# A change to a kernel

A Trainium2 kernel in raw Bass. Each change is traced through the code before it is run; then its result is given, and at the end why.

## The inputs

From the reference program:

~~~python
D_MODEL = 2048
BATCH = 1
SEQ = 256
DEPTH = 2
HEAD_DIM = 128
GRID_W = 64
Q_BLOCK = 128
ROPE_THETA = 10000.0
EPS = 1e-6
A_HEADS = 4
A_KV_HEADS = 2
B_HEADS = 4
B_NOPE = 128
B_ROPE = 64
B_V = HEAD_DIM
B_Q_RANK = 384
B_KV_RANK = 256
C_HEADS = 4
C_KV_HEADS = 2
WINDOW = 128
D_HEADS = 4
D_HALF = HEAD_DIM // 2
N_BUCKETS = 32
MAX_DISTANCE = 128
N_BIAS_HEADS = C_HEADS + D_HEADS
D_FF = 4 * D_MODEL
N_MOD = 6
SPLIT_SIZES = (A_HEADS * HEAD_DIM, A_KV_HEADS * HEAD_DIM, A_KV_HEADS * HEAD_DIM,
               B_Q_RANK, B_KV_RANK, B_ROPE,
               C_HEADS * HEAD_DIM, C_KV_HEADS * HEAD_DIM, C_KV_HEADS * HEAD_DIM,
               D_HEADS * HEAD_DIM, D_HEADS * HEAD_DIM, D_HEADS * HEAD_DIM)
IN_COLS = sum(SPLIT_SIZES)
SPLIT_POINTS = tuple(int(v) for v in np.cumsum(SPLIT_SIZES)[:-1])
MIX_WIDTH = (A_HEADS + B_HEADS + C_HEADS + D_HEADS) * HEAD_DIM
kernel_name = 'hybrid_parallel_head_group_encoder'
_drawn_inputs = setup_inputs
def setup_inputs(seed: int = 0) -> dict:
    key = jax.random.key(seed)
    ks = jax.random.split(key, 21)
    def nrm(k, shape, scale):
        return jax.random.normal(k, shape, jnp.float32) * scale
    def gain(k, shape):
        return 1.0 + 0.02 * jax.random.normal(k, shape, jnp.float32)
    return {
        'x': nrm(ks[0], (BATCH, SEQ, D_MODEL), 1.0),
        'c': nrm(ks[1], (BATCH, D_MODEL), 1.0),
        'w_ada': nrm(ks[2], (DEPTH, D_MODEL, N_MOD * D_MODEL), 0.5 * D_MODEL ** -0.5),
        'b_ada': nrm(ks[3], (DEPTH, N_MOD * D_MODEL), 0.02),
        'norm1': gain(ks[4], (DEPTH, D_MODEL)),
        'w_in': nrm(ks[5], (DEPTH, D_MODEL, IN_COLS), D_MODEL ** -0.5),
        'a_q_norm': gain(ks[6], (DEPTH, HEAD_DIM)),
        'a_k_norm': gain(ks[7], (DEPTH, HEAD_DIM)),
        'b_q_norm': gain(ks[8], (DEPTH, B_Q_RANK)),
        'b_kv_norm': gain(ks[9], (DEPTH, B_KV_RANK)),
        'b_w_uq': nrm(ks[10], (DEPTH, B_Q_RANK, B_HEADS * (B_NOPE + B_ROPE)), B_Q_RANK ** -0.5),
        'b_w_ukv': nrm(ks[11], (DEPTH, B_KV_RANK, B_HEADS * (B_NOPE + B_V)), B_KV_RANK ** -0.5),
        'c_sink': nrm(ks[12], (DEPTH, C_HEADS), 1.0),
        'd_lambda': nrm(ks[13], (DEPTH, 4, D_HALF), 0.1),
        'd_sub_norm': gain(ks[14], (DEPTH, HEAD_DIM)),
        'w_out': nrm(ks[15], (DEPTH, MIX_WIDTH, D_MODEL), MIX_WIDTH ** -0.5),
        'norm2': gain(ks[16], (DEPTH, D_MODEL)),
        'w_ff1': nrm(ks[17], (DEPTH, D_MODEL, D_FF), D_MODEL ** -0.5),
        'w_ff2': nrm(ks[18], (DEPTH, D_FF, D_MODEL), D_FF ** -0.5),
        'rel_bias': nrm(ks[19], (N_BUCKETS, N_BIAS_HEADS), 0.5),
        'final_norm': gain(ks[20], (D_MODEL,)),
    }
def setup_inputs(seed=0):
    import zlib
    import numpy as np
    out = dict(_drawn_inputs(seed))
    spreads = {}
    factors = {'norm1': 8.0,
     'a_q_norm': 8.0,
     'a_k_norm': 8.0,
     'b_q_norm': 8.0,
     'b_kv_norm': 8.0,
     'b_w_uq': 2.945,
     'c_sink': 8.0,
     'd_lambda': 8.0,
     'd_sub_norm': 8.0,
     'norm2': 4.598,
     'final_norm': 2.866}
    for name, (base, spread) in spreads.items():
        noise = np.random.default_rng([zlib.crc32(name.encode()), seed]).standard_normal(out[name].shape)
        drawn = base * np.exp(spread * noise) if base else spread * noise
        out[name] = __import__('jax').numpy.asarray(drawn.astype(out[name].dtype))
    for name, factor in factors.items():
        out[name] = (out[name] * factor).astype(out[name].dtype)
    return out
~~~

## The kernel

This version passes the check below. Parts that the changes do not touch are left out, as marked.

~~~python
import math
from contextlib import ExitStack
import concourse.bass as bass
from concourse import mybir
F32 = mybir.dt.float32
F32R = mybir.dt.float32r
ALU = mybir.AluOpType
ACT = mybir.ActivationFunctionType
AX_X = mybir.AxisListType.X
P = 128
SEQ = 256
TOK = SEQ // P
D = 2048
KT = D // P
DEPTH = 2
N_MOD = 6
HD = 128
EPS = 1e-6
COLS = 512
STEPS = KT // 2
# ... lines 21 to 24 left out
GROUPS = 4
GROUP_BLOCKS = 8
GSTEPS = GROUP_BLOCKS * STEPS
R0, R1 = 0, 1
W_IN_BLOCKS = [(1024, 512, R0, 0), (1536, 192, R0, 512),
               (2752, 512, R1, 0), (3264, 512, R1, 512), (3776, 512, R1, 1024),
               (0, 512, R0, 0), (512, 512, R0, 512),
               (1728, 512, R1, 0), (2240, 512, R1, 512)]
N_IN = len(W_IN_BLOCKS)
N_OUT = D // COLS
MIX_STEPS = (N_IN + N_OUT) * STEPS
LAYER_TILES = MIX_STEPS + GROUPS * GSTEPS
W_OUT_ROWS = [4, 6, 12, 14, 0, 2, 8, 10]
B_QR, B_KVR, B_NOPE, B_ROPE = 384, 256, 128, 64
HEADS = [(g, i) for g in "BDAC" for i in range(4)]
ROW_TILE = {"A": 0, "B": 4, "C": 8, "D": 12}
SCALE = {"A": HD ** -0.5, "B": (B_NOPE + B_ROPE) ** -0.5, "C": HD ** -0.5, "D": (HD // 2) ** -0.5}
LAM_INIT = [0.8 - 0.6 * math.exp(-0.3 * l) for l in range(DEPTH)]
MASKED = -3.0e38
ADA_LAYER = N_MOD * D // COLS
ADA_FIRST = 2 * D // COLS
ADA_MIX = [(8, 12), (36, 8)]
ADA_MLP = [(20, 4), (44, 1)]
# ... lines 48 to 59 stand in the diff
    return sums
def ada_stores(at, lag):
    return {q + lag: b for q, b in ada_sums(at).items()}
def ada_loads(at, lead):
    loads = {}
    for tile in range(len(at) // 2):
        loads.setdefault(max(0, at[2 * tile] - lead), []).append(tile)
    return loads
C_IDENT, C_FLIP, C_ACOS, C_ASIN, C_SCOS, C_SSIN, C_END = 0, 128, 256, 512, 768, 896, 1024
# ... lines 69 to 81 stand in the diff
        jobs[STEPS * (b + 1)].append(("evac_in", b))
    jobs[17] += [("b_squares", 0), ("b_rstd", 0)]
    jobs[18] += [("b_scale", 0)]
    jobs[19] += [("b_t", 0)]
    for u in range(7):
# ... lines 87 to 100 stand in the diff
            if g == "D" and stage == "out":
# ... lines 102 to 114 stand in the diff
        staged = sorted((x for x in jobs[s] if x[0] in LAGS), key=lambda x: x[1])
        order[s] = [x for x in fixed if x[0] != "gate_row"] + staged + \
                   [x for x in fixed if x[0] == "gate_row"]
    return order
JOBS = make_jobs()
S0, S1, TB, OB = range(4)
UP_BANK = [S0, S1, TB, S0, S1, TB, S0]
QK_BANK = [S0, S1, TB, S0]
def banks_of(kind, arg):
# ... lines 124 to 129 left out
    if kind == "qk_t":
        return [QK_BANK[arg[1]]]
    if kind == "scores":
        return [S0, S1] if HEADS[arg][0] == "D" else [arg % 2]
    if kind in ("probs_t", "d_t", "gate_row"):
        return [TB]
    if kind in ("pv", "ada_columns"):
        return [OB]
    return []
SETUP_USES = {S0: 2, S1: 2, TB: 1, OB: 0}
FLIP_BANKS = [S0, S1, TB, S0, S1, TB, S0, S1]
class Uses:
    def __init__(self):
        self.at = {}
        n = {S0: 0, S1: 0, TB: 0, OB: 0}
        def use(key, banks):
            self.at[key] = [(b, n[b]) for b in banks]
            for b in banks:
                n[b] += 1
        use(("setup", "t"), [S0])
        use(("setup", "par"), [S1])
        use(("setup", "bias0"), [TB])
        use(("setup", "bias1"), [S1])
        for h in range(8):
            use(("setup", "flip", h), [FLIP_BANKS[h]])
        for a in range(ADA_FIRST):
            use(("ada", a), [OB])
        for l in range(DEPTH):
            for u in range(8):
# ... lines 159 to 168 stand in the diff
            for b in (S0, S1):
                n[b] += GROUPS * 4
            first, count = ADA_MLP[l]
            for b in range(GROUPS * count):
                use(("ada", first + b), [OB])
            for j in range(4):
                use(("gate2_row", l, j), [TB])
USES = Uses().at
def build(nc, a):
    ctx = ExitStack()
    with ctx:
# ... lines 180 to 183 left out
        x = sb("x", [P, TOK, D])
# ... lines 185 to 187 left out
        mid_lo = sb("mid_lo", [P, KT, SEQ], F32R)
        w_raw = sb("w_raw", [P, W_SLOTS, 2, COLS])
        w_hi = sb("w_hi", [P, S_SLOTS, 2, COLS], F32R)
        w_lo = sb("w_lo", [P, S_SLOTS, 2, COLS], F32R)
        stage = sb("stage", [P, ADA_MIX_SLOTS * 2 * COLS + 11 * SEQ])
        ada_raw = stage[:, 0:ADA_SLOTS * 2 * COLS].rearrange("p (s t n) -> p s t n", s=ADA_SLOTS, t=2)
        qk = stage[:, ADA_MIX_SLOTS * 2 * COLS:].rearrange("p (h n) -> p h n", h=11)
        proj = sb("proj", [P, 5120])
        bias = sb("bias", [P, 8, 384])
        b_up_w = sb("b_up_w", [P, 3 * 768 + 2 * 1024])
        ada_acc = sb("ada_acc", [P, 2, COLS])
        probs_all = sb("probs_all", [P, 3 * COLS])
        rope_buf = sb("rope_buf", [P, 2, 768])
        consts = sb("consts", [P, C_END])
        mods = sb("mods", [P, DEPTH, N_MOD * KT])
        par_t = sb("par_t", [P, Q_END + DEPTH * N_MOD * KT])
        gains = sb("gains", [P, DEPTH, 2, HD])
        sink = sb("sink", [P, DEPTH * 4])
        cs = sb("cs", [P, KT])
        stats = sb("stats", [P, ST_END])
# ... lines 208 to 215 left out
        region = [proj[:, 0:2048].rearrange("p (t n) -> p t n", t=TOK),
                  proj[:, 2048:5120].rearrange("p (t n) -> p t n", t=TOK)]
        gate_row = proj[:, 0:D]
        hidden = proj[:, 2048:4096].rearrange("p (q t n) -> p q t n", q=2, t=TOK)
        added = proj[:, 4096:5120].rearrange("p (t n) -> p t n", t=TOK)
# ... lines 221 to 229 left out
        probs_t = probs_all[:, 2 * COLS:].rearrange("p (t n) -> p t n", t=TOK)
# ... lines 231 to 256 left out
        w_used = sem("w_used")
        act_evac = sem("act_evac")
# ... lines 259 to 276 left out
        a_squares = sem("a_squares")
        a_ready = sem("a_ready")
# ... lines 279 to 285 left out
        head_lo = sem("head_lo")
# ... lines 287 to 296 left out
        def evac_of(l, i):
            if i < N_IN:
                return act_evac, ACT_EVACS * l + 2 * (i + 1)
            if i < N_IN + N_OUT:
                return dve_evac, DVE_EVACS * l + 2 * (i - N_IN + 1)
            return ff_evac_of(l, 0, i - N_IN - N_OUT)
# ... lines 303 to 312 left out
        def value_of(h):
            g, i = HEADS[h]
            if g == "B":
                return b_v[:, :, HD * i:HD * (i + 1)]
            if g == "D":
                return region[R1][:, :, 1024 + HD * i:1024 + HD * (i + 1)]
            first = {"A": 768, "C": 768}[g] + HD * (i // 2)
            return region[R0 if g == "A" else R1][:, :, first:first + HD]
        def ada_use(blk):
            return USES["ada", blk][0][1]
        def ada_slot(where, tile):
            return tile % ADA_PHASES[where][2]
        ADA_PHASES = {}
        landed = [0] * ADA_SLOTS
        for where, first, count, slots in [("setup", 0, ADA_FIRST, ADA_SLOTS)] + [
                phase for l in range(DEPTH) for phase in (
                    (f"mix{l}", *ADA_MIX[l], ADA_MIX_SLOTS),
                    (f"mlp{l}", ADA_MLP[l][0], GROUPS * ADA_MLP[l][1], ADA_SLOTS))]:
            ADA_PHASES[where] = (first, list(landed), slots)
            for slot in range(slots):
                landed[slot] += 16 * count * STEPS // slots
        def ada_landed_count(where, blk, tile):
            first, before, slots = ADA_PHASES[where]
            per = 16 * STEPS // slots
            return blk * per + (before[tile % slots] - first * per + 16 * (tile // slots + 1))
        def last_ada_before(k):
            return ada_use([7, 19, 31, 43][k]) + 1
        block = ctx.enter_context(nc.Block())
        @block.sync
        def _(sp):
            def load_w(l, n, source, width=COLS, slot=None):
                total = LAYER_TILES * l + n
                if not (isinstance(total, int) and total < W_SLOTS):
                    sp.wait_ge(w_hi_ready, total - W_SLOTS + 1)
                    sp.wait_ge(w_lo_ready, total - W_SLOTS + 1)
                sp.dma_start(w_raw[:, slot, :, 0:width], source).then_inc(w_landed[slot], 16)
            def mix_tile(l, n):
                b, s = divmod(n, STEPS)
                if b < N_IN:
                    c0, width = W_IN_BLOCKS[b][0:2]
                    w = a["w_in"][l].rearrange("(t p) n -> p t n", p=P)
# ... lines 354 to 360 stand in the diff
                n = MIX_STEPS + g * GSTEPS + q
                if i < 4:
                    w = a["w_ff1"][l].rearrange("(t p) n -> p t n", p=P)
                    source = w[:, 2 * s:2 * s + 2, bass.ds(g * (4 * COLS) + i * COLS, COLS)]
                else:
                    w = a["w_ff2"][l].rearrange("(t p) n -> p t n", p=P)
                    source = w[:, bass.ds(g * KT + 2 * s, 2), COLS * (i - 4):COLS * (i - 3)]
                load_w(l, n, source, COLS, q % W_SLOTS)
            def load_ada(where, blk, j, l, tile):
                slot = ada_slot(where, tile)
                first, _, slots = ADA_PHASES[where]
                if isinstance(blk, int) and blk and blk == first and tile < ADA_MIX_SLOTS:
                    slots = ADA_MIX_SLOTS
                if not (isinstance(blk, int) and blk == 0 and tile < slots):
                    sp.wait_ge(ada_acc_done, blk * (2 * STEPS) + 2 * (tile - slots + 1))
                w = a["w_ada"][l].rearrange("(p t) n -> p t n", t=KT)
                sp.dma_start(ada_raw[:, slot], w[:, 2 * tile:2 * tile + 2, bass.ds(j * COLS, COLS)]
                             ).then_inc(ada_landed[slot], 16)
            sp.dma_start(cs[:, :], a["c"][0].rearrange("(p t) -> p t", t=KT)).then_inc(c_landed, 16)
            for b in range(ADA_FIRST):
                for s in range(STEPS):
# ... lines 382 to 387 left out
            def mlp_group(l, g, last):
                first, count = ADA_MLP[l]
                loads = ada_loads(ADA_MLP_AT[l], 1)
                for q in range(GSTEPS):
                    for tile in loads.get(q, ()):
                        i, s = divmod(tile, STEPS)
                        blk = g * count + (first + i)
                        al = 0 if isinstance(blk, int) and blk < ADA_LAYER else 1
                        if isinstance(blk, int) and blk == ADA_MLP[l][0] and s == ADA_MIX_SLOTS:
                            for b, k in USES[l, "scores", 15]:
                                sp.wait_ge(full[b], k + 1)
                        load_ada(f"mlp{l}", blk, g * count + (first + i - ADA_LAYER * al), al, s)
                    if q + W_SLOTS < GSTEPS:
                        ff_tile(l, g, q + W_SLOTS)
                    elif not last:
# ... lines 403 to 431 left out
            for t in range(TOK):
                sp.wait_ge(x_new, 16 * DEPTH + t + 1)
# ... lines 434 to 436 left out
        def _(act):
            chain = [0]
            def link(ins):
                chain[0] += 1
                ins.then_inc(act_prev, 1)
                act.wait_ge(act_prev, chain[0])
            def split(l, n, slot_n, width=COLS):
                total = LAYER_TILES * l + n
                act.wait_ge(w_landed[slot_n % W_SLOTS], landed_count(l, n, slot_n))
                if not (isinstance(total, int) and total < S_SLOTS):
                    act.wait_ge(w_used, total - S_SLOTS + 1)
# ... lines 448 to 525 left out
            def job(l, kind, arg):
                if kind == "evac_in":
                    c0, width, r, d0 = W_IN_BLOCKS[arg]
                    act.wait_ge(w_used, LAYER_TILES * l + STEPS * (arg + 1))
# ... lines 530 to 534 left out
                    if arg == 5:
                        b, k = USES[l, "pv", 3][0]
                        act.wait_ge(full[b], k + 1)
                    if arg == 7:
                        b, k = USES[l, "pv", 7][0]
                        act.wait_ge(full[b], k + 1)
                    for t in range(TOK):
                        act.activation(region[r][:, t, d0:d0 + width],
                                       mm[2 * (arg % 2) + t][:, 0:width], ACT.Copy
                                       ).then_inc(act_evac, 1)
                elif kind == "b_scale":
                    act.wait_ge(b_rstd, l + 1)
                    for t in range(TOK):
                        for i, (c, w) in enumerate(((0, B_QR), (B_QR, B_KVR))):
                            act.activation(region[R0][:, t, c:c + w], region[R0][:, t, c:c + w],
                                           ACT.Copy, scale=stats[:, ST_B + 2 * i + t:ST_B + 2 * i + t + 1]
                                           ).then_inc(b_scaled, 1)
                elif kind == "b_up":
                    b, k = USES[l, "b_up", arg][0]
                    act.wait_ge(full[b], k + 1)
                    if arg == 2:
                        if l:
                            act.wait_ge(a_ready, l)
                        act.activation(rope_buf[:, 0, :].rearrange("p (t h n) -> p t h n", t=2, h=6)[:, :, 0:4],
                                       bank[b][:, :].rearrange("p (t h n) -> p t h n", t=2, h=4),
                                       ACT.Copy).then_inc(read[b], 1)
                    else:
# ... lines 562 to 566 left out
                        if arg == 0:
                            act.wait_ge(ada_acc_done, 16 * ADA_MIX[l][0])
                        if arg == 5:
                            act.wait_ge(rope_done, 2 * l + 1)
                        act.activation(dst, src, ACT.Copy).then_inc(read[b], 1)
                elif kind == "b_rope_t":
                    for i, (b, k) in enumerate(USES[l, "b_rope_t", 0]):
                        act.wait_ge(full[b], k + 1)
                        if i == 0:
                            act.activation(qk[:, 8:10], bank[b][:, :].rearrange("p (h n) -> p h n", h=2),
                                           ACT.Copy).then_inc(read[b], 1)
# ... lines 578 to 587 stand in the diff
                elif kind == "qk_t":
                    g, i = arg
                    b, k = USES[l, "qk_t", arg][0]
                    act.wait_ge(full[b], k + 1)
                    act.activation(qk[:, 2 * i:2 * i + 2], bank[b][:, :].rearrange("p (h n) -> p h n", h=2),
                                   ACT.Copy).then_inc(read[b], 1)
                elif kind == "exp":
                    h, (g, i) = arg, HEADS[arg]
                    act.wait_ge(nmax_ready, 16 * l + h + 1)
                    maps = range(2) if g == "D" else [h % 2]
                    if g in "AB" and h >= 2:
                        b, k = USES[l, "probs_t", h - 2 if g == "B" or h > 9 else 7][0]
                        act.wait_ge(full[b], k + 1)
                    for n, m in enumerate(maps):
# ... lines 602 to 611 left out
                    if g == "C":
                        act.activation(head_stat(h, 12, 2), head_stat(h, 14, 2), ACT.Exp
                                       ).then_inc(exp_ready, 1)
                elif kind == "probs_t":
                    b, k = USES[l, "probs_t", arg][0]
                    act.wait_ge(full[b], k + 1)
                    if arg or l:
                        pb, pk = USES[l, "pv", arg - 1][0] if arg else USES[l - 1, "pv", 15][0]
                        act.wait_ge(full[pb], pk + 1)
                    act.activation(probs_t, bank[b][:, :].rearrange("p (t n) -> p t n", t=TOK),
                                   ACT.Copy).then_inc(read[b], 1)
                elif kind == "out":
                    g, i = HEADS[arg]
                    b, k = USES[l, "pv", arg][0]
                    act.wait_ge(full[b], k + 1)
                    act.activation(mid_hi[:, ROW_TILE[g] + i, :], bank[b][:, 0:SEQ], ACT.Copy
# ... lines 628 to 646 left out
                elif kind == "d_t":
# ... lines 648 to 650 left out
                    act.activation(mid_hi[:, ROW_TILE["D"] + i, :], d_f32, ACT.Copy).then_inc(head_hi, 1)
# ... lines 652 to 663 left out
            def mlp_group(l, g, base, final=False):
                last = final and l + 1 == DEPTH
                for q in range(GSTEPS + 1):
# ... lines 667 to 669 left out
                    if s == 0 and 1 <= i <= 4:
                        act.wait_ge(w_used, base + LAYER_TILES * l + STEPS * i)
                        for t in range(TOK):
                            act.activation(hidden[:, (i - 1) % 2, t, :],
                                           mm[2 * ((N_IN + N_OUT + i - 1) % 2) + t][:, :], ACT.Relu
                                           ).then_inc(act_evac, 1)
                    if s == 1 and 1 <= i <= 4:
                        for t in range(TOK):
                            hid = hidden[:, (i - 1) % 2, t, :]
                            act.wait_ge(act_evac, ff_evac_of(l, g, i - 1)[1] - 1 + t)
# ... lines 680 to 711 left out
        def _(dve):
            chain = [0]
            def link(ins):
                chain[0] += 1
                ins.then_inc(dve_prev, 1)
                dve.wait_ge(dve_prev, chain[0])
# ... lines 718 to 720 left out
            def split(l, n, slot_n, width=COLS):
                dve.wait_ge(w_hi_ready, LAYER_TILES * l + n + 1)
# ... lines 723 to 726 left out
            def ada_op(where, blk, i, o, reduced):
# ... lines 728 to 733 left out
                if o == 0:
                    if reduced is not None:
                        dve.wait_ge(full[OB], reduced)
# ... lines 737 to 742 left out
            def ada_store(k, l, j4):
                dve.wait_ge(full[OB], k + 1)
                dve.tensor_tensor(mods[:, l, bass.ds(j4, 4)], bank[OB][:, 0:4],
                                  par_t[:, bass.ds(j4 + (Q_END + 96 * l), 4)], ALU.add).then_inc(read[OB], 1)
# ... lines 747 to 773 left out
            def norm(k):
# ... lines 775 to 779 left out
                dve.wait_ge(read[OB], i)
                q = (Q_NORM1, Q_NORM2)[second] + KT * l
                scale = mods[:, l, KT * (3 * second + 1):KT * (3 * second + 2)]
                dve.scalar_tensor_tensor(out=coef[:, :], in0=scale, scalar=1.0, in1=par_t[:, q:q + KT],
                                         op0=ALU.add, op1=ALU.mult).then_inc(coef_ready, 1)
                dve.wait_ge(coef_ready, k + 1)
                def lo(u):
                    j, t = divmod(u, TOK)
                    dve.wait_ge(in_hi_ready, 8 * k + u + 1)
                    at = (slice(None), slice(4 * j, 4 * j + 4), slice(P * t, P * (t + 1)))
                    dve.tensor_tensor(in_lo[at], h_f32[:, u % 2, :].rearrange("p (k n) -> p k n", k=4),
                                      in_hi[at].bitcast(F32), ALU.subtract).then_inc(in_lo_ready, 1)
                for u in range(8):
# ... lines 793 to 797 left out
                    dve.tensor_tensor(h_f32[:, u % 2, :].rearrange("p (k n) -> p k n", k=4),
                                      bank[b][:, :].rearrange("p (k n) -> p k n", k=4),
                                      coef[:, 4 * j:4 * j + 4].unsqueeze(2).broadcast_to([P, 4, P]),
                                      ALU.mult).then_inc(read[b], 1)
# ... lines 802 to 804 left out
            def job(l, kind, arg):
                if kind == "b_squares":
                    dve.wait_ge(act_evac, evac_of(l, 1)[1])
                    if l:
                        dve.wait_ge(a_ready, l)
# ... lines 810 to 830 left out
                elif kind == "rowmax":
# ... lines 832 to 862 left out
                    else:
                        k = 2 * len(maps)
                        dve.tensor_scalar(nm[:, 0:k], mx[:, 0:k], -SCALE[g] if g in "AB" else -1.0, None,
                                          ALU.mult).then_inc(nmax_ready, 1)
                elif kind == "normalise":
# ... lines 868 to 877 left out
                    k = 4 if g == "D" else 2
                    link(dve.reciprocal(total[:, 0:k], total[:, 0:k]))
                    if g == "D":
                        link(dve.tensor_scalar(total[:, 2:4], total[:, 2:4], lam[:, 12 + l:13 + l], None,
                                               ALU.mult))
                        for t in range(TOK):
                            mark(dve.tensor_scalar(probs[:, 0, t, :], probs[:, 0, t, :], total[:, t:t + 1],
                                                   None, ALU.mult))
                        dve.wait_ge(dve_prev, chain[0])
                        for t in range(TOK):
                            ins = dve.scalar_tensor_tensor(out=probs[:, 0, t, :], in0=probs[:, 1, t, :],
                                                           scalar=total[:, 2 + t:3 + t], in1=probs[:, 0, t, :],
                                                           op0=ALU.mult, op1=ALU.add)
                    else:
                        for t in range(TOK):
                            ins = dve.tensor_scalar(probs[:, h % 2, t, :], probs[:, h % 2, t, :],
                                                    total[:, t:t + 1], None, ALU.mult)
                    ins.then_inc(probs_ready, 1)
                elif kind == "out":
                    g, i = HEADS[arg]
                    b, k = USES[l, "pv", arg][0]
                    dve.wait_ge(head_hi, 16 * l + arg + 1)
                    r = ROW_TILE[g] + i
                    dve.tensor_tensor(mid_lo[:, r, :], bank[b][:, 0:SEQ], mid_hi[:, r, :].bitcast(F32),
                                      ALU.subtract).then_inc(read[b], 1)
                elif kind == "d_t":
# ... lines 904 to 906 left out
                    if i:
                        dve.wait_ge(head_lo, 4 * l + i)
                    dve.tensor_scalar(d_f32, bank[b][:, 0:SEQ], par_t[:, Q_DSUB + l:Q_DSUB + l + 1],
                                      1.0 - LAM_INIT[l], ALU.mult, ALU.mult).then_inc(read[b], 1)
                    dve.wait_ge(head_hi, 16 * l + arg + 1)
                    r = ROW_TILE["D"] + i
                    dve.tensor_tensor(mid_lo[:, r, :], d_f32, mid_hi[:, r, :].bitcast(F32), ALU.subtract
                                      ).then_inc(head_lo, 1)
                elif kind == "update_x":
                    update_x(l, *arg)
            def update_x(l, j, k):
                chunk = slice(COLS * j, COLS * (j + 1))
# ... lines 919 to 925 stand in the diff
                    if j:
                        dve.wait_ge(x_new, x_events(l, False, j - 1) - 1 + t)
                    dve.tensor_tensor(added[:, t, :], mm[2 * ((N_IN + j) % 2) + t][:, :],
                                      gate_row[:, chunk], ALU.mult).then_inc(dve_evac, 1)
                else:
                    dve.wait_ge(dve_evac, DVE_EVACS * l + 2 * j + 1 + t)
                    dve.tensor_tensor(x[:, t, chunk], x[:, t, chunk], added[:, t, :], ALU.add
                                      ).then_inc(x_new, 1)
            def add_products(l, g, base, j, t):
                chunk = slice(COLS * j, COLS * (j + 1))
                i = 4 + j
                product = mm[2 * ((N_IN + N_OUT + i) % 2) + t][:, :]
                if t == 0:
                    dve.wait_ge(w_used, base + LAYER_TILES * l + STEPS * (i + 1))
# ... lines 940 to 949 left out
            def gate_sum(l, j, t):
                chunk = slice(COLS * j, COLS * (j + 1))
# ... lines 952 to 954 left out
                ins = dve.tensor_tensor(y[t][:, chunk], y[t][:, chunk], bank[b][:, :], ALU.mult)
# ... lines 956 to 960 left out
            def add_sum(l, j, t):
                chunk = slice(COLS * j, COLS * (j + 1))
# ... lines 963 to 970 left out
            def mlp_group(l, g, base, final=False):
                last = final and l + 1 == DEPTH
                first, count = ADA_MLP[l]
                at = ADA_MLP_AT[l]
                stores = ada_stores(at, 2)
                for q in range(GSTEPS + 1):
# ... lines 977 to 979 left out
                    if s in (3, 4) and 1 <= i <= 4:
# ... lines 981 to 983 left out
                        dve.tensor_tensor(mid_lo[:, r:r + 2, :],
# ... lines 985 to 1000 left out
                    for o in range(len(at)):
                        if at[o] == q:
                            b = o // KT
                            blk = g * count + (first + b)
                            k = g * count + (ada_use(first) + b)
                            early = isinstance(g, int) and g == 0 and b < 2
                            reduced = ada_use(first - 1) + 1 if early else k if count == 1 else k - 1
                            ada_op(f"mlp{l}", blk, b, o % KT, reduced)
                    if q in stores:
                        b = stores[q]
                        blk = g * count + (first + b)
                        al = 0 if isinstance(blk, int) and blk < ADA_LAYER else 1
                        ada_store(g * count + (ada_use(first) + b), al,
                                  (g * count + (first + b - ADA_LAYER * al)) * 4)
            split(0, 0, 0)
            split(0, 1, 1)
            for l in range(DEPTH):
                norm(2 * l)
                first, count = ADA_MIX[l]
                at = ADA_MIX_AT[l]
                stores = mix_sums(l)
                for n in range(MIX_STEPS + 1):
# ... lines 1023 to 1037 stand in the diff
                    mlp_group(l, g, MIX_STEPS + g * GSTEPS)
                mlp_group(l, GROUPS - 1, MIX_STEPS + (GROUPS - 1) * GSTEPS, True)
            dve.wait_ge(x_squared, 8 * (2 * DEPTH + 1))
            dve.tensor_reduce(stats[:, ST_END - 4:ST_END - 2], sq_sum[:, :, :], AX_X, ALU.add
                              ).then_inc(sq_summed, 1)
            dve.wait_ge(rstd_ready, 2 * DEPTH + 1)
            dve.wait_ge(up_w_landed, 16 * (2 * DEPTH + 1))
            for t in range(TOK):
                dve.scalar_tensor_tensor(out=x[:, t, :], in0=x[:, t, :], scalar=rstd[:, t:t + 1],
                                         in1=final_gain, op0=ALU.mult, op1=ALU.mult).then_inc(x_new, 1)
        @block.gpsimd
        def _(pool):
            chain = [0]
            def link(ins):
                chain[0] += 1
                ins.then_inc(pool_prev, 1)
                pool.wait_ge(pool_prev, chain[0])
            def root(out, src, n, inverse_count):
                link(pool.tensor_scalar(src, src, inverse_count, EPS, ALU.mult, ALU.add))
                return pool.tensor_tensor(out, src, halves[:, 0:n], ALU.pow)
            def norm_root(k):
                pool.wait_ge(sq_summed, k + 2)
                s = stats[:, ST_END - 4:ST_END - 2]
                root(rstd[:, :], s, TOK, 1.0 / D).then_inc(rstd_ready, 1)
# ... lines 1062 to 1065 left out
            link(pool.affine_select(out=c_bias, in_=c_bias, compare_op=ALU.is_ge, fill=MASKED, base=0,
# ... lines 1067 to 1069 left out
            def norm(k):
                norm_root(k)
                l, second = divmod(k, 2)
                for u in range(8):
# ... lines 1074 to 1078 left out
                    pool.tensor_tensor(h, h, shift.unsqueeze(2).broadcast_to([P, 4, P]), ALU.add
                                       ).then_inc(h_shifted, 1)
            for l in range(DEPTH):
                norm(2 * l)
                pool.wait_ge(b_squares, 4 * (l + 1))
                s = stats[:, ST_B + 4:ST_B + 8]
                link(pool.tensor_scalar(s[:, 0:2], s[:, 0:2], 1.0 / B_QR, EPS, ALU.mult, ALU.add))
                link(pool.tensor_scalar(s[:, 2:4], s[:, 2:4], 1.0 / B_KVR, EPS, ALU.mult, ALU.add))
                pool.tensor_tensor(stats[:, ST_B:ST_B + 4], s, halves[:, 0:4], ALU.pow).then_inc(b_rstd, 1)
                v = rope_buf[:, 0, :].rearrange("p (t h n) -> p t h n", t=2, h=6)
                w = rope_buf[:, 1, :].rearrange("p (t h n) -> p t h n", t=2, h=6)
# ... lines 1090 to 1093 left out
                for h in (4, 5):
                    link(pool.tensor_copy(v[:, :, h, :], region[R0][:, :, B_QR + B_KVR:B_QR + B_KVR + B_ROPE]))
                half = B_ROPE // 2
                for t in range(TOK):
                    def over(x2, c0, c1, heads=6):
                        return x2[:, t, c0:c1].unsqueeze(1).broadcast_to([P, heads, c1 - c0])
                    link(pool.tensor_tensor(w[:, t, :, 0:half], v[:, t, :, half:], over(sin, 0, half), ALU.mult))
                    link(pool.tensor_tensor(w[:, t, :, half:], v[:, t, :, 0:half], over(sin, half, 2 * half),
                                            ALU.mult))
# ... lines 1103 to 1125 stand in the diff
                        for lo, hi in ((0, 32), (32, 0)):
                            link(pool.tensor_tensor(
                                w[:, :, m + lo:m + lo + 32], v[:, :, m + hi:m + hi + 32],
                                sin[:, t, f, lo:lo + 32].unsqueeze(1).broadcast_to([P, 6, 32]), ALU.mult))
                    link(pool.tensor_tensor(v, v, cos[:, t, :].unsqueeze(1).broadcast_to([P, 6, HD]), ALU.mult))
                    pool.tensor_tensor(v, v, w, ALU.add).then_inc(pool_prev, 1)
                    chain[0] += 1
                pool.wait_ge(pool_prev, chain[0])
                pool.tensor_copy(stats[:, ST_END - 2:ST_END - 1], halves[:, 0:1]).then_inc(a_ready, 1)
                norm(2 * l + 1)
            norm_root(2 * DEPTH)
        @block.tensor
        def _(pe):
# ... lines 1139 to 1156 left out
            def ada_columns(k, par, done):
                own(OB, k)
                pe.wait_ge(ada_acc_done, done)
                for c in range(4):
                    ins = pe.matmul(bank[OB][:, c:c + 1], ada_acc[:, par, P * c:P * (c + 1)], ones[:, 0:1],
                                    start=(c == 0), stop=True, skip_group_check=True)
                ins.then_inc(full[OB], 1)
            for blk in range(ADA_FIRST):
                ada_columns(blk, blk % 2, 16 * (blk + 1))
            def step(total, slot_n, hi, lo, rows, width, pair, first, last):
# ... lines 1167 to 1177 left out
                ins.then_inc(w_used, 1)
# ... lines 1179 to 1193 left out
            def job(l, kind, arg):
# ... lines 1195 to 1239 left out
                elif kind == "b_rope_t":
                    pe.wait_ge(rope_done, 2 * (l + 1))
                    v = rope_buf[:, 0, :].rearrange("p (t h n) -> p t (h n)", t=2, h=6)
# ... lines 1243 to 1245 left out
                            own(b, k)
                        for t in range(TOK):
                            c = SEQ * (n % 2) + P * t
                            ins = transpose(bank[b][:, c:c + P], v[:, t, P * n:P * (n + 1)])
                        if n:
                            ins.then_inc(full[b], 1)
                elif kind == "qk_t":
# ... lines 1253 to 1264 stand in the diff
                            c = HD * (2 * i + n)
                            ins = transpose(bank[b][:, SEQ * n + P * t:SEQ * n + P * (t + 1)],
                                            r[:, t, c:c + HD])
                    ins.then_inc(full[b], 1)
                elif kind == "scores":
                    h, (g, i) = arg, HEADS[arg]
                    if i == 0:
                        keys = {"B": [(l, "b_up", u) for u in range(5)] + [(l, "b_rope_t", 0)],
                                "D": [(l, "qk_t", ("D", u)) for u in range(4)],
                                "A": [(l, "qk_t", ("A", u)) for u in range(3)],
                                "C": [(l, "qk_t", ("C", u)) for u in range(3)]}[g]
# ... lines 1276 to 1278 left out
                    for n, (b, k) in enumerate(uses):
                        own(b, k)
                        for t in range(TOK):
# ... lines 1282 to 1288 left out
                            elif g == "D":
# ... lines 1290 to 1296 left out
                elif kind == "probs_t":
# ... lines 1298 to 1301 left out
                    m = 0 if g == "D" else h % 2
# ... lines 1303 to 1307 left out
                elif kind == "pv":
                    h, (g, i) = arg, HEADS[arg]
                    b, k = uses[0]
                    own(b, k)
                    tb, tk = USES[l, "probs_t", h][0]
                    pe.wait_ge(read[tb], tk + 1)
                    v = value_of(h)
                    if g == "B" and i == 0:
# ... lines 1316 to 1321 stand in the diff
                                ins = pe.matmul(bank[b][:, P * t:P * (t + 1)],
                                                probs_t[:, kt, P * t:P * (t + 1)], v[:, kt, :],
                                                start=(kt == 0), stop=(kt == 1))
                    else:
                        for kt in range(TOK):
                            ins = pe.matmul(bank[b][:, 0:SEQ], v[:, kt, :], probs_t[:, kt, :],
                                            start=(kt == 0), stop=(kt == 1))
                    ins.then_inc(full[b], 1)
                elif kind == "d_t":
                    b, k = uses[0]
                    own(b, k)
                    pb, pk = USES[l, "pv", arg][0]
# ... lines 1334 to 1337 left out
                elif kind == "gate_row":
                    b, k = uses[0]
                    if arg == 0:
                        pe.wait_ge(read[OB], gate_known(l))
                    gate_chunk(b, k, l, 2, arg)
            def gate_known(l):
                return ada_use(ADA_LAYER * l + 11) + 1
            def main_bank_free(sv):
                s, v = sv
                pe.wait_ge(s, v)
            for l in range(DEPTH):
                norm(2 * l)
# ... lines 1350 to 1355 stand in the diff
                                main_bank_free(evac_of(l, i - 2))
                            elif l:
                                main_bank_free(ff_evac_of(l - 1, GROUPS - 1, 6 + i))
                        if n == 0:
                            pe.wait_ge(in_lo_ready, 16 * l + 8)
                        if i == N_IN and s == 0:
                            pe.wait_ge(head_lo, 4 * (l + 1))
                        if i == N_IN and s >= 4:
                            b, k = USES[l, "pv", 9 + 2 * (s - 4)][0]
                            pe.wait_ge(read[b], k + 1)
                        total = LAYER_TILES * l + n
                        if i < N_IN:
                            step(total, n, in_hi, in_lo, 2 * s, W_IN_BLOCKS[i][1], i % 2, s == 0,
                                 s == STEPS - 1)
# ... lines 1370 to 1380 stand in the diff
                    sums = ada_sums(ADA_MLP_AT[l])
                    for q in range(GSTEPS):
                        i, s = divmod(q, STEPS)
                        if s == 0:
                            if i >= 2:
                                main_bank_free(ff_evac_of(l, g, i - 2))
                            else:
                                main_bank_free((dve_evac, g * 8 + (DVE_EVACS * l + 2 * N_OUT - 2 * (1 - i))))
# ... lines 1389 to 1393 left out
                        total = base + LAYER_TILES * l + q
                        src = (in_hi, in_lo) if i < 4 else (mid_hi, mid_lo)
                        step(total, q, *src, 2 * s, COLS, (N_IN + N_OUT + i) % 2, s == 0,
                             s == STEPS - 1)
                        if q in sums:
                            b = sums[q]
                            ada_columns(g * count + (ada_use(first) + b), b % 2,
                                        (g * count + (first + b + 1)) * 16)
# ... lines 1402 to 1411 left out
                        if final and i >= 4 and s == 6:
                            b, k = USES["gate2_row", l, i - 4][0]
                            pe.wait_ge(read[OB], ada_use(ADA_LAYER * l + 20 + i - 4) + 1)
                            gate_chunk(b, k, l, 5, i - 4)
                mlp_group(0, MIX_STEPS)
                with pe.Fori(1, GROUPS - 1) as g:
                    mlp_group(g, MIX_STEPS + g * GSTEPS)
                mlp_group(GROUPS - 1, MIX_STEPS + (GROUPS - 1) * GSTEPS, True)
# ... lines 1420 to 1440 left out
        for at, n in ((C_ACOS, 0), (C_ASIN, 1)):
# ... lines 1442 to 1470 left out
~~~

## The check

Each version is built for the chip and then run in the instruction-level simulator with its race detector on. The run must end, and the outputs must be finite and agree with the reference within bounds. A version can fail by a data race, a semaphore race, a deadlock, NaN or inf, wrong values, a read of memory that it has not written, or a refusal by the build. The simulator fills memory that was never written with NaN and refuses most reads of bytes that still belong to an earlier tile.

## Change 1, to the kernel above

~~~diff
--- before.py
+++ after.py
@@ -48,12 +48,12 @@
 def ada_steps(blocks, first, span):
     ops = 2 * STEPS * blocks
     return [first + o * span // ops for o in range(ops)]
-ADA_MIX_AT = [ada_steps(ADA_MIX[l][1], 0, 98) for l in range(DEPTH)]
+ADA_MIX_AT = [ada_steps(ADA_MIX[l][1], 0, 99) for l in range(DEPTH)]
 ADA_MLP_AT = [ada_steps(ADA_MLP[0][1], 2, 58), ada_steps(ADA_MLP[1][1], 2, 36)]
 def ada_sums(at, taken=()):
     sums = {}
     for b in range(len(at) // (2 * STEPS)):
-        q = at[2 * STEPS * b + 2 * STEPS - 1] + 1
+        q = at[2 * STEPS * b + 2 * STEPS - 1] + 2
         while q in taken:
             q += 1
         sums[q] = b
@@ -69,13 +69,16 @@
 Q_NORM1, Q_NORM2, Q_BQ, Q_BKV, Q_DSUB, Q_END = 0, 32, 64, 70, 74, 76
 ST_HEAD, ST_END = 16, 16 * 16 + 64
 ST_B, ST_A, ST_D = 256, 264, 288
-HEAD_START = [29, 31, 33, 35, 42, 45, 48, 51, 65, 67, 68, 70, 73, 74, 75, 76]
-LAGS = {"scores": 0, "rowmax": 0, "exp": 1, "normalise": 2, "probs_t": 3, "pv": 4, "out": 4,
+HEAD_START = [29, 31, 33, 35, 40, 43, 46, 49, 63, 65, 67, 69, 74, 76, 77, 79]
+LAGS = {"scores": 0, "rowmax": 0, "exp": 1, "normalise": 1, "probs_t": 3, "pv": 4, "out": 4,
         "d_norm": 5, "d_t": 6}
-LAGS_LAST = {"scores": 0, "rowmax": 0, "exp": 0, "normalise": 1, "probs_t": 1, "pv": 2, "out": 2}
+W_OUT_ORDER = [(0, s) for s in range(6)] + [(1, s) for s in range(6)] + [(0, 6), (0, 7), (1, 6), (1, 7)] \
+    + [(b, s) for b in (2, 3) for s in range(STEPS)]
+W_OUT_END = [N_IN * STEPS + W_OUT_ORDER.index((b, STEPS - 1)) + 1 for b in range(N_OUT)]
 def mix_sums(l):
     d = [HEAD_START[h] for h in range(len(HEADS)) if HEADS[h][0] == "D"]
-    return ada_sums(ADA_MIX_AT[l], [s + k for s in d for k in range(LAGS["pv"], LAGS["d_norm"])])
+    return ada_sums(ADA_MIX_AT[l], [s + k for s in d
+                                     for k in range(LAGS["pv"] + 1, LAGS["d_norm"] + 1)])
 def make_jobs():
     jobs = {s: [] for s in range(MIX_STEPS + 1)}
     for b in range(N_IN):
@@ -87,14 +90,17 @@
         jobs[21 + u].append(("b_up", u))
     jobs[24].append(("b_rope", 0))
     jobs[28].append(("b_rope_t", 0))
-    jobs[40] += [("qk_t", ("D", 0)), ("qk_t", ("D", 1))]
-    jobs[41] += [("qk_t", ("D", 2)), ("qk_t", ("D", 3))]
-    jobs[58] += [("a_squares", 0)]
-    jobs[63] += [("qk_t", ("A", 0)), ("qk_t", ("A", 1))]
-    jobs[64] += [("qk_t", ("A", 2))]
-    jobs[72] += [("qk_t", ("C", 0)), ("qk_t", ("C", 1)), ("qk_t", ("C", 2))]
+    jobs[37] += [("qk_t", ("D", 0)), ("qk_t", ("D", 1))]
+    jobs[38] += [("qk_t", ("D", 2)), ("qk_t", ("D", 3))]
+    jobs[50] += [("a_squares", 0)]
+    jobs[57] += [("a_squares", 1)]
+    jobs[61] += [("qk_t", ("A", 0)), ("qk_t", ("A", 1))]
+    jobs[62] += [("qk_t", ("A", 2))]
+    jobs[70] += [("qk_t", ("C", 0))]
+    jobs[71] += [("qk_t", ("C", 1))]
+    jobs[73] += [("qk_t", ("C", 2))]
     for h, (g, _) in enumerate(HEADS):
-        lags = LAGS_LAST if g == "C" else LAGS
+        lags = LAGS
         for stage, lag in sorted(lags.items(), key=lambda x: x[1]):
             if g != "D" and stage in ("d_norm", "d_t"):
                 continue
@@ -102,13 +108,13 @@
                 continue
             jobs[HEAD_START[h] + lag].append((stage, h))
     for j in range(4):
-        jobs[76 + j].append(("gate_row", j))
+        jobs[80 + j].append(("gate_row", j))
     for j in range(N_OUT):
-        end = STEPS * (N_IN + j + 1)
+        end = W_OUT_END[j]
         for k in range(4):
-            jobs[min(end + k, MIX_STEPS)].append(("update_x", (j, k)))
+            jobs[min(end + k // 2, MIX_STEPS)].append(("update_x", (j, k)))
         for t in range(TOK):
-            jobs[min(end + 4 + t, MIX_STEPS)].append(("square_x", (j, t)))
+            jobs[min(end + 2, MIX_STEPS)].append(("square_x", (j, t)))
     order = {}
     for s in jobs:
         fixed = [x for x in jobs[s] if x[0] not in LAGS]
@@ -159,10 +165,10 @@
                 use(("norm", 2 * l, u), [u % 2])
             sums = mix_sums(l)
             for s in range(MIX_STEPS + 1):
+                if s in sums:
+                    use(("ada", ADA_MIX[l][0] + sums[s]), [OB])
                 for kind, arg in JOBS[s]:
                     use((l, kind, arg), banks_of(kind, arg))
-                if s in sums:
-                    use(("ada", ADA_MIX[l][0] + sums[s]), [OB])
             for u in range(8):
                 use(("norm", 2 * l + 1, u), [u % 2])
             self.at["mlp", l] = dict(n)
@@ -354,7 +360,8 @@
                     load_w(l, n, w[:, 2 * s:2 * s + 2, c0:c0 + width], width, n % W_SLOTS)
                 else:
                     w = a["w_out"][l].rearrange("(t p) n -> p t n", p=P)
-                    c0, r = COLS * (b - N_IN), W_OUT_ROWS[s]
+                    j, s = W_OUT_ORDER[n - N_IN * STEPS]
+                    c0, r = COLS * j, W_OUT_ROWS[s]
                     load_w(l, n, w[:, r:r + 2, c0:c0 + COLS], COLS, n % W_SLOTS)
             def ff_tile(l, g, q):
                 i, s = divmod(q, STEPS)
@@ -578,10 +585,11 @@
                         else:
                             act.activation(qk[:, 10], bank[b][:, 0:SEQ], ACT.Copy).then_inc(read[b], 1)
                 elif kind == "a_squares":
-                    act.wait_ge(head_lo, 4 * (l + 1))
+                    if arg:
+                        act.wait_ge(a_squares, 12 * l + 8)
                     for t in range(TOK):
-                        for h in range(6):
-                            act.activation(rope_buf[:, t, HD * h:HD * (h + 1)],
+                        for h in (range(4), range(4, 6))[arg]:
+                            act.activation(added[:, t, HD * (h % 4):HD * (h % 4 + 1)],
                                            region[R0][:, t, HD * h:HD * (h + 1)], ACT.Square,
                                            accum_out=stats[:, ST_A + 6 * t + h:ST_A + 6 * t + h + 1]
                                            ).then_inc(a_squares, 1)
@@ -919,7 +927,7 @@
                 t = k % TOK
                 if k < TOK:
                     if k == 0:
-                        dve.wait_ge(w_used, LAYER_TILES * l + STEPS * (N_IN + j + 1))
+                        dve.wait_ge(w_used, LAYER_TILES * l + W_OUT_END[j])
                         if j == 0:
                             b, u = USES[l, "gate_row", 3][0]
                             dve.wait_ge(read[b], u + 1)
@@ -1023,15 +1031,15 @@
                     m = n + S_SLOTS
                     if n < MIX_STEPS:
                         split(l, m, m, block_width(l, min(m // STEPS, N_IN + N_OUT)))
+                    if n in stores:
+                        b = first + stores[n]
+                        ada_store(ada_use(b), b // ADA_LAYER, 4 * (b % ADA_LAYER))
                     for kind, arg in JOBS[n]:
                         job(l, kind, arg)
                     for o in range(len(at)):
                         if at[o] == n:
                             b = first + o // KT
                             ada_op(f"mix{l}", b, b, o % KT, ada_use(b - 2) + 1)
-                    if n in stores:
-                        b = first + stores[n]
-                        ada_store(ada_use(b), b // ADA_LAYER, 4 * (b % ADA_LAYER))
                 norm(2 * l + 1)
                 mlp_group(l, 0, MIX_STEPS)
                 with dve.Fori(1, GROUPS - 1) as g:
@@ -1103,23 +1111,28 @@
                     link(pool.tensor_tensor(v[:, t], v[:, t], over(cos, 0, 2 * half), ALU.mult))
                     ins = pool.tensor_tensor(v[:, t], v[:, t], w[:, t], ALU.add)
                     ins.then_inc(rope_done, 1)
+                def a_scale(h0, h1, t, n):
+                    v = region[R0][:, t, HD * h0:HD * h1].rearrange("p (h n) -> p h n", n=HD)
+                    s = stats[:, ST_A + 6 * t + h0:ST_A + 6 * t + h1]
+                    link(root(s, s, h1 - h0, 1.0 / HD))
+                    link(pool.tensor_tensor(v, v, s.unsqueeze(2).broadcast_to([P, h1 - h0, HD]), ALU.mult))
+                    link(pool.tensor_tensor(v, v, gains[:, l, n, :].unsqueeze(1).broadcast_to([P, h1 - h0, HD]),
+                                            ALU.mult))
                 for i in range(4):
                     pool.wait_ge(d_squares, 2 * (4 * l + i + 1))
                     s = stats[:, ST_D + 2 * i:ST_D + 2 * i + 2]
                     root(s, s, 2, 1.0 / HD).then_inc(d_rstd, 1)
+                    if i >= 2:
+                        pool.wait_ge(a_squares, 12 * l + 4 * (i - 1))
+                        a_scale(0, 4, i - 2, 0)
                 pool.wait_ge(a_squares, 12 * (l + 1))
-                s = stats[:, ST_A:ST_A + 12]
-                link(root(s, s, 12, 1.0 / HD))
+                for t in range(TOK):
+                    a_scale(4, 6, t, 1)
+                pool.wait_ge(head_lo, 4 * (l + 1))
                 cos = consts[:, C_ACOS:C_ASIN].rearrange("p (t n) -> p t n", t=2)
                 sin = consts[:, C_ASIN:C_SCOS].rearrange("p (t h n) -> p t h n", t=2, h=2)
                 for t in range(TOK):
                     v = region[R0][:, t, 0:768].rearrange("p (h n) -> p h n", h=6)
-                    link(pool.tensor_tensor(v, v, s[:, 6 * t:6 * t + 6].unsqueeze(2).broadcast_to([P, 6, HD]),
-                                            ALU.mult))
-                    for n, (h0, h1) in enumerate(((0, 4), (4, 6))):
-                        link(pool.tensor_tensor(v[:, h0:h1], v[:, h0:h1],
-                                                gains[:, l, n, :].unsqueeze(1).broadcast_to([P, h1 - h0, HD]),
-                                                ALU.mult))
                     w = rope_buf[:, t, :].rearrange("p (h n) -> p h n", h=6)
                     for f in range(2):
                         m = 64 * f
@@ -1253,12 +1266,10 @@
                     g, i = arg
                     b, k = uses[0]
                     own(b, k)
-                    if i == 0:
-                        if g == "A":
-                            pe.wait_ge(a_ready, l + 1)
-                        else:
-                            last = {"D": 4, "C": 8}[g]
-                            pe.wait_ge(act_evac, evac_of(l, last)[1])
+                    if g == "A":
+                        pe.wait_ge(a_ready, l + 1)
+                    else:
+                        pe.wait_ge(act_evac, evac_of(l, {"D": 2, "C": 7}[g] + i // 2)[1])
                     r = region[R0 if g == "A" else R1]
                     for n in range(2):
                         for t in range(TOK):
@@ -1316,6 +1327,8 @@
                         for u in (5, 6):
                             vb, vk = USES[l, "b_up", u][0]
                             pe.wait_ge(read[vb], vk + 1)
+                    if g == "D" and i == 0:
+                        pe.wait_ge(act_evac, evac_of(l, 4)[1])
                     if g == "D":
                         for t in range(TOK):
                             for kt in range(TOK):
@@ -1350,6 +1363,9 @@
                 sums = mix_sums(l)
                 for n in range(MIX_STEPS + 1):
                     i, s = divmod(n, STEPS)
+                    if N_IN <= i < N_IN + N_OUT:
+                        i, s = W_OUT_ORDER[n - N_IN * STEPS]
+                        i += N_IN
                     if n < MIX_STEPS:
                         if s == 0:
                             if i >= 2:
@@ -1370,11 +1386,11 @@
                         else:
                             step(total, n, mid_hi, mid_lo, W_OUT_ROWS[s], COLS, i % 2, s == 0,
                                  s == STEPS - 1)
-                    for kind, arg in JOBS[n]:
-                        job(l, kind, arg)
                     if n in sums:
                         b = ADA_MIX[l][0] + sums[n]
                         ada_columns(ada_use(b), b % 2, 16 * (b + 1))
+                    for kind, arg in JOBS[n]:
+                        job(l, kind, arg)
                 norm(2 * l + 1)
                 def mlp_group(g, base, final=False):
                     first, count = ADA_MLP[l]
~~~

### Trace

1. The diff, hunk by hunk.
 - `ADA_MIX_AT` span becomes 99; sums move one step later.
 - `HEAD_START` and `LAGS` change; `LAGS_LAST` goes; `W_OUT_ORDER` and `W_OUT_END` are new; `mix_sums` avoids other steps.
 - `make_jobs`: `qk_t`, `a_squares` (now two parts), `gate_row`, `update_x` and `square_x` move.
 - `Uses`, the DVE loop and the PE loop put the ada sum before the step's jobs (bank OB).
 - The SP load, the `update_x` wait and the PE step follow the new w_out order.
 - ACT `a_squares`: the `head_lo` wait goes, and the discarded squares go to `added` instead of `rope_buf`.
 - GpSimd: `a_scale` normalises earlier; `head_lo` is waited for before the rope.
 - PE `qk_t` waits per block; D `pv` waits for block 4.

2. The w_out order by hand. `W_OUT_ORDER` has (0,0..5) at indices 0..5, (1,0..5) at 6..11, then (0,6), (0,7), (1,6), (1,7) at 12..15. With `N_IN * STEPS` = 72, `W_OUT_END` is [86, 88, 96, 104].
 SP, PE and DVE use the same list. Block 1 starts at n=78 and waits for `evac_of(l, 8)`, which ACT issues at step 72. Block 2 starts at n=88 and waits for DVE's evacuation of block 0, issued from step 86. `LAYER_TILES * l + W_OUT_END[j]` counts exactly the steps through the last one of block j. Nothing is out of line here.

3. Are the C rows ready for the delayed s=6 and 7? Block 0 runs (0,6) at n=84 and waits for the read of `pv` 13, issued at 76+4=80. (0,7) at n=85 waits for `pv` 15, issued at 79+4=83. Block 1's last steps follow on the same PE queue. That order holds.

4. The OB order. `Uses`, DVE and PE all now place the ada use before the jobs of the step, so the counts of `full[OB]` and `read[OB]` advance alike in all three. `mix_sums` excludes `pv`+1 to `d_norm`, consistent with moving the sum to the front of its step. No mismatch shows.

5. D transposes: block 2 is evacuated by ACT at step 24 and block 3 at step 32, and the transposes stand at 37 and 38. With i = 0, 1 the PE waits for block 2, with i = 2, 3 for block 3; columns `HD * (2 * i + n)` are 0..511 and 512..1023 respectively, which match. D `pv` reads columns 1024.. and has its own wait for block 4, evacuated at step 40.

6. The new destination of the squares. `added = proj[:, 4096:5120]` split by t gives `added[:, 0]` = proj columns 4096..4607 and `added[:, 1]` = 4608..5119.
 `region[R1]` is `proj[:, 2048:5120]` with 1536 columns per t, so t=1 begins at 3584. `added[:, 0]` is therefore R1 t=1 columns 512..1023, and `added[:, 1]` is R1 t=1 columns 1024..1535.
 Who owns these bytes at step 50? Block 3 `(3264, 512, R1, 512)` is D's keys, block 4 `(3776, 512, R1, 1024)` D's values.

7. D's keys: their last reads are the transposes of step 38. ACT evacuates those PSUM results after waiting for `full`, long before step 50. The overwrite by t=0 is harmless.

8. D's values: `value_of` for D returns `region[R1][:, :, 1024 + HD * i:1024 + HD * (i + 1)]`, and `pv` reads `v[:, kt, :]` for both kt. For kt=1 that is proj columns 4608 + 128i, exactly `added[:, 1, HD * i:HD * (i + 1)]`.
 The order `"BDAC"` makes D heads 4..7, starting at 40, 43, 46, 49. With lag 4 their `pv` jobs stand at 44, 47, 50 and 53. `a_squares` part 0 stands at 50 and writes `added[:, 1, 0:512]` for h = 0..3, covering all four heads' values.

9. Does a wait hold the squares until `pv` 7? Part 0 has no wait: `if arg:` guards the only one, and `head_lo`, which waited for all D heads, is gone from ACT. Among earlier printed ACT waits, `probs_t` 6 at step 49 waits for `pv` 5. `evac_in` 5 waits for `pv` 3. `evac_in` 7 waits for `pv` 7, but only at step 64. In step 50 the fixed jobs precede the staged ones, so the squares come before the remaining ACT work of that step. No printed wait there covers `pv` 6 or 7.

10. PE side. `pv` 6 waits for `read[TB]` of `probs_t` 6, which ACT issues in step 49, before the squares. Thus the PE read for head 6 and the ACT write of t=1 have no edge either way. The Trainium skill's architecture overview says engines run in parallel and order only by semaphores; this is that case.
 For head 7, `probs_t` stands at 52, behind the squares on ACT's queue. `pv` 7 waits for it, so it would multiply by squares of A's queries instead of D's values: finite but wrong.

11. The squares' input. Part 1 at step 57 reads R0 columns 512..767, which `evac_in` 6 writes on ACT at step 56. Its only printed wait, `a_squares` at `12 * l + 8`, is met by step 50's increments, and D's last head job is at 55. The MLP code does wait on `act_evac` before ACT rereads `hidden`. The Trainium skill's Vector engine page reports stale same-engine reads without a semaphore, a ScalarE accumulator case included; this pair is a second suspect, less certain because left-out ACT lines (`split`) might carry an edge.

12. GpSimd: `a_scale(0, 4, t, 0)` waits for `12 * l + 4` and then `+ 8`, counts that ACT's in-order t loop reaches as each t's four squares finish. Heads 4, 5 wait for 12(l+1). Writes to `rope_buf` wait for `head_lo`. The operands are SBUF only. This part holds.

13. Weighing: the overwrite of D's values while `pv` 6 may read them is unordered on every schedule, and `pv` 7 would read corrupted values later still. With the race detector on, the unordered access is expected to be reported ahead of the comparison of values. The forecast is a data race on `proj` columns 4608..5119, with wrong values as the next likeliest form.

Verdict before the run: it fails with a data race (chance of passing: 4 in 100).

### Result

The version failed with a data race.

~~~text
RaceCondition: Single-core race (core 0)
READ(proj) without proper synchronization with prior op WRITE(proj) which is Activation instruction #188, but this READ is only synchronized with Activation instructions through #181.
Prior Instruction I-4027 : ACT Activation out=[dt.float32@proj_set+4864:[[5120, 128], [1, 128]], dt.float32@stats_set+272:[[320, 128], [1, 1]]] in=[dt.float32@proj_set+1280:[[5120, 128], [1, 128]], 0, 1, 0] func=ActivationFunctionType.Square  update:S[a_squares]++1
Current Instruction I-13070 :  PE Matmult out=[dt.float32@po_set:[[512, 128], [1, 128]]] in=[dt.float32@proj_set+4864:[[5120, 128], [1, 128]], dt.float32@probs_all_set+1280:[[1536, 128], [1, 128]]] start_tensor_calc=False stop_tensor_calc=True tile_size=(128, 128) tile_position=(0, 0) 
~~~

## Trying a fix

Steps 8 to 10: write #188, at proj column 4864, is part 0's square for t=1, h=2; the PE read is `pv` 6's kt=1 value, covered only through #181. The squares need dead columns: D's transposed keys. Step 11's rereads also need `act_evac` waits.

~~~diff
--- before.py
+++ after.py
@@ -588,7 +588,8 @@
                     if arg:
                         act.wait_ge(a_squares, 12 * l + 8)
+                    act.wait_ge(act_evac, evac_of(l, 5 + arg)[1])
                     for t in range(TOK):
                         for h in (range(4), range(4, 6))[arg]:
-                            act.activation(added[:, t, HD * (h % 4):HD * (h % 4 + 1)],
+                            act.activation(region[R1][:, t, 512 + HD * (h % 4):512 + HD * (h % 4 + 1)],
                                            region[R0][:, t, HD * h:HD * (h + 1)], ACT.Square,
                                            accum_out=stats[:, ST_A + 6 * t + h:ST_A + 6 * t + h + 1]
~~~

R1 columns 512 to 1023 hold D's keys, last read by the transposes whose `full` counts ACT awaits at step 38; `evac_in` 8 refills them at step 72, after the `a_ready` chain. The eight slots of part 0 stay distinct, and the new waits count evacuations issued earlier on ACT, so they cannot deadlock. A left-out alias of those columns, or a fault elsewhere in the schedule that the race hid, remains the risk; a pass is likelier. Chance of passing: 77 in 100.

The patched version passed the check.

The run confirms that the named overlap is gone and that the waits do not deadlock; the patched version was not run on a chip. The new columns cure the fault and keep the squares at steps 50 and 57.

"Step 11's rereads also need `act_evac` waits" is unproven: no run with the new columns left them out, and an edge in left-out ACT lines could make them redundant. By the printed lines R1 columns 0 to 511, D's queries, would also serve until `evac_in` 7 at step 64; no run tried them.

## Why change 1 failed

The deciding rule comes from the code and the message: accesses of two engines to the same bytes, at least one of them a write, need an order between them, by one semaphore edge or a chain of them. The earlier kernel wrote the squares to `rope_buf`, behind the `head_lo` wait that followed all D heads, so neither the address nor the moment could touch D's values.

A chip would be harmed too (not run): by the waits, `pv` 7 always follows the squares and would multiply by them.

The trace in hindsight. Steps 6 to 10 decided it: the column arithmetic, the missing ACT wait and the PE's edge to `probs_t` 6, which ACT issues before the squares. The message confirms that pair.

Step 11's second suspect, the unguarded reread of freshly evacuated `region[R0]`, is guarded in the patched version by `act.wait_ge(act_evac, evac_of(l, 5 + arg)[1])`. That wait also guards part 0, which rereads block 5 evacuated at step 48; step 11 named only part 1.

The value corruption by `pv` 7 in step 10 remains unshown, since the race ended the run.

To carry over. When a write moves into another view of a shared buffer, or loses a wait, compute its columns against every other view of that buffer, and where they overlap find the wait, or chain of waits, that puts the last reader of the old bytes before the new write.
